# A change to a kernel

A Trainium2 kernel in Tile. Each change is traced through the code before it is run; then its result is given, and at the end why.

## The inputs

From the reference program:

~~~python
D_MODEL = 1024
BATCH = 1
SEQ = 512
DEPTH = 2
CHUNK = 64
Q_BLOCK = 128
EPS = 1e-6
ROPE_THETA = 10000.0
SB_HEAD_DIM = 64
SB_WIDTH = D_MODEL // 2
SB_HEADS = SB_WIDTH // SB_HEAD_DIM
DF_HEAD_DIM = 64
DF_WIDTH = D_MODEL - SB_WIDTH
DF_HEADS = DF_WIDTH // (2 * DF_HEAD_DIM)
MIX_WIDTH = SB_WIDTH + DF_WIDTH
PROJ_WIDTH = 3 * SB_WIDTH + 3 * DF_WIDTH
D_FF = 4 * D_MODEL
kernel_name = "hybrid_stickbreak_diffattn_sqrelu"
_drawn_inputs = setup_inputs
def setup_inputs(seed: int = 0) -> dict:
    key = jax.random.key(seed)
    ks = jax.random.split(key, 14)
    f32 = jnp.float32
    out_scale = (2.0 * DEPTH) ** -0.5
    x = jax.random.normal(ks[0], (BATCH, SEQ, D_MODEL), f32)
    w_in = jax.random.normal(ks[1], (DEPTH, D_MODEL, PROJ_WIDTH), f32) * D_MODEL ** -0.5
    w_o = jax.random.normal(ks[2], (DEPTH, MIX_WIDTH, D_MODEL), f32) * (MIX_WIDTH ** -0.5) * out_scale
    attn_norm = 1.0 + 0.02 * jax.random.normal(ks[3], (DEPTH, D_MODEL), f32)
    subln_norm = 1.0 + 0.02 * jax.random.normal(ks[4], (DEPTH, 2 * DF_HEAD_DIM), f32)
    lam_q1 = 0.1 * jax.random.normal(ks[5], (DEPTH, DF_HEAD_DIM), f32)
    lam_k1 = 0.1 * jax.random.normal(ks[6], (DEPTH, DF_HEAD_DIM), f32)
    lam_q2 = 0.1 * jax.random.normal(ks[7], (DEPTH, DF_HEAD_DIM), f32)
    lam_k2 = 0.1 * jax.random.normal(ks[8], (DEPTH, DF_HEAD_DIM), f32)
    mlp_norm = 1.0 + 0.02 * jax.random.normal(ks[9], (DEPTH, D_MODEL), f32)
    w_ff1 = jax.random.normal(ks[10], (DEPTH, D_MODEL, D_FF), f32) * D_MODEL ** -0.5
    w_ff2 = jax.random.normal(ks[11], (DEPTH, D_FF, D_MODEL), f32) * (D_FF ** -0.5) * out_scale
    final_norm = 1.0 + 0.02 * jax.random.normal(ks[12], (D_MODEL,), f32)
    return {"x": x, "w_in": w_in, "w_o": w_o, "attn_norm": attn_norm,
            "subln_norm": subln_norm, "lam_q1": lam_q1, "lam_k1": lam_k1,
            "lam_q2": lam_q2, "lam_k2": lam_k2, "mlp_norm": mlp_norm,
            "w_ff1": w_ff1, "w_ff2": w_ff2, "final_norm": final_norm}
def setup_inputs(seed=0):
    import zlib
    import numpy as np
    out = dict(_drawn_inputs(seed))
    spreads = {}
    factors = {'attn_norm': 4.3, 'subln_norm': 8.0, 'mlp_norm': 3.566, 'final_norm': 2.888}
    for name, (base, spread) in spreads.items():
        noise = np.random.default_rng([zlib.crc32(name.encode()), seed]).standard_normal(out[name].shape)
        drawn = base * np.exp(spread * noise) if base else spread * noise
        out[name] = __import__('jax').numpy.asarray(drawn.astype(out[name].dtype))
    for name, factor in factors.items():
        out[name] = (out[name] * factor).astype(out[name].dtype)
    return out
~~~

## The kernel

This version passes the check below. Parts that the changes do not touch are left out, as marked.

~~~python
import math
from contextlib import ExitStack
import concourse.bass as bass
import concourse.tile as tile
from concourse import mybir
from concourse.masks import make_identity
from concourse._compat import with_exitstack
F32 = mybir.dt.float32
F32R = mybir.dt.float32r
BF16 = mybir.dt.bfloat16
AF = mybir.ActivationFunctionType
ALU = mybir.AluOpType
AX = mybir.AxisListType
PSUM = bass.MemoryType.PSUM
P = 128
S = 512
D = 1024
L = 2
FF = 4096
KC = D // P
FC = FF // P
GROUPS = 4
GP = FC // GROUPS // 2
EPS = 1e-6
SCALE = 0.125
NEG = -1.0e30
MMC = 0.000422
ORDER = ("d0", "w0", "d1", "w1", "d2", "w2", "d3", "w3", "s0", "u0", "s1", "u1", "s2", "u2", "s3", "u3")
LAG2, LAG3, KSB = 2, 3, 7
MTB = 1
TB = 5
RST = 2
WARM = 10
RA, RB, DLY_V = (21, 20), (32, 31), 3.5
MAN = ()
_CTX = {}
DLY_R, DLY_D, DLY_S = 3.5, 8.0, 6.0
TAIL, ATT, DENSE, CAP = 6.0, 54.0, 145.0, 0.1
FORMS = ("11", "x3", "x2", "22", "x1", "21", "x4")
SIDE = {"11": 0, "x4": 1, "21": 2, "x3": 3, "x1": 4, "x2": 5, "22": 6}
HOME = {"11": 0, "x1": 0, "x3": 1, "x2": 1, "x4": 1, "22": 2, "21": 2}
CAME = (4, 5, 6, 7, 0, 1, 2, 3)
QUADS = ("11", "12", "22", "21")
SBQ, SBK, SBV, DFQ, DFK, DFV = (i * 512 for i in range(6))
def _unit_list():
    units = []
    def qk(l, cq, ck, b):
        units.append(("p", l, cq + b * P))
        units.append(("p", l, ck + b * P))
# ... lines 50 to 69 left out
_UNITS = _unit_list()
_RING = [i for i, u in enumerate(_UNITS) if u[0] != "f"]
_SLOT = {u: n for n, u in enumerate(_RING)}
_QUAD = [(l, g, q, c) for l in range(L) for g in range(GROUPS) for c in range(GP // 2) for q in QUADS]
class _Weights:
    def __init__(self, nc, dram, rawp, splp):
        self.nc, self.dram, self.rawp = nc, dram, rawp
        self.loaded = self.split = self.used = self.turn = 0
        self.raw, self.tiles, self.home, self.then = {}, {}, {}, {}
        self.depth = 3
        self.pools = [splp]
        self.owner = {}
    def load(self, n):
        while self.loaded < min(n, len(_RING)):
            i = _RING[self.loaded]
            t = self.rawp.tile([P, 1024], F32, tag="raw", name=f"raw{i}")
            self.nc.sync.dma_start(t, self.dram[self.loaded])
            self.raw[i] = t
            self.loaded += 1
    def split_part(self, i, a, b):
# ... lines 90 to 92 left out
        if i not in self.tiles:
# ... lines 94 to 96 left out
            hi = self.pools[k // 2].tile([P, 1024], F32R, tag="whi", name=f"whi{i}")
            lo = self.pools[k // 2].tile([P, 1024], F32R, tag="wlo", name=f"wlo{i}")
# ... lines 99 to 102 left out
        self.last = h, nc.vector.tensor_tensor(
            out=lo[:, a:b], in0=raw[:, a:b], in1=hi[:, a:b].bitcast(F32), op=ALU.subtract)
    def spot(self, i):
        n = 2 * len(self.pools) if _UNITS[i][0] in "1f" else 2
        return self.turn % n if self.turn < n else 0
    def do_split(self, n, ahead=None):
        while self.split < min(n, len(_UNITS)):
            i = self.split
# ... lines 111 to 122 left out
            for fn in self.then.pop(i, ()):
                fn()
    def next(self, kind, alone=False):
        i = self.used
        assert _UNITS[i][0] in kind
        self.used += 1
        if i > 0 and not alone:
            self.do_split(i + 2 * len(self.pools), i)
        return self.tiles.pop(i)
@with_exitstack
def trunk(ctx, tc, xT, w, w2, gains, gfin, lamv, cos, sin, out):
    nc = tc.nc
    cp = ctx.enter_context(tc.tile_pool(name="cp", bufs=1))
    wraw = ctx.enter_context(tc.tile_pool(name="wraw", bufs=3))
    wspl = ctx.enter_context(tc.tile_pool(name="wspl", bufs=2))
    ps = ctx.enter_context(tc.tile_pool(name="ps", bufs=2, space=PSUM))
    banks = {"t": 2, "mm": 2, "s": 3, "o": 1}
    turn = [0]
    def bank(tag, name):
        if tag == "any":
            tag = ("mm", "s", "s", "mm", "s")[turn[0] % 5]
            turn[0] += 1
        return ps.tile([P, 512], F32, tag=tag, name=name, bufs=banks[tag])
    if MAN:
        ctx.enter_context(tc.manual_schedule(engines={getattr(mybir.EngineType, e) for e in MAN}))
    W = _Weights(nc, w, wraw, wspl)
    cp.tile([P, 96], F32, tag="lead", name="lead")
    x = cp.tile([P, KC, S], F32, tag="x", name="x")
    h_hi = cp.tile([P, KC, S], F32R, tag="h_hi", name="h_hi")
    h_lo = cp.tile([P, KC, S], F32R, tag="h_lo", name="h_lo")
    ssq = cp.tile([P, S], F32, tag="ssq", name="ssq")
    rbc = cp.tile([P, S], F32, tag="rbc", name="rbc")
    cos_t = cp.tile([P, S], F32, tag="cos", name="cos_t")
    sin_t = cp.tile([P, S], F32, tag="sin", name="sin_t")
    edge = cp.tile([P, S], F32, tag="edge", name="edge")
    ident = edge[:, 384:512]
    lam_sm = cp.tile([P, L, 2], F32, tag="lamsm", name="lam_sm")
    lam_ex = cp.tile([P, L, 2], F32, tag="lamex", name="lam_ex")
    g_all = cp.tile([P, 42], F32, tag="g", name="g_all")
    nc.scalar.dma_start(g_all, gains)
    raws = [wraw.tile([P, 1024], F32, tag="raw", name=f"raw{i}") for i in range(2)]
# ... lines 164 to 172 left out
    ones = cp.tile([P, 1], F32, tag="ones", name="ones")
    nc.vector.memset(ones, 1.0)
    mhalf = cp.tile([P, 4], F32, tag="mhalf", name="mhalf")
    nc.vector.memset(mhalf, -0.5)
    nc.gpsimd.memset(edge[:, 0:384], 0.0)
    prime = cp.tile([P, 1], F32, tag="prime", name="prime")
# ... lines 179 to 183 left out
    def gcol(which, l, c):
        i = {"attn": l * 8, "mlp": 16 + l * 8, "final": 32, "sub": 40 + l}[which] + c
        return g_all[:, i : i + 1]
    nlam = cp.tile([P, L], F32, tag="nlam", name="nlam")
    gsub = cp.tile([P, L], F32, tag="gsub", name="gsub")
    rcol = cp.tile([P, 4], F32, tag="rcol", name="rcol")
    ms = cp.tile([P, 4], F32, tag="ms", name="ms")
    chi = cp.tile([P, 4], F32R, tag="chi", name="chi")
    clo = cp.tile([P, 4], F32, tag="clo", name="clo")
    ones_r = cp.tile([P, 1], F32R, tag="onesr", name="ones_r")
    nc.vector.memset(ones_r.bitcast(F32), 1.0)
    fin = cp.tile([P, 24], F32, tag="fin", name="fin")
    cp.tile([P, 88], F32, tag="trail", name="trail")
    def split(hi, lo, src):
        nc.scalar.activation(hi, src, AF.Copy)
        nc.vector.tensor_tensor(out=lo, in0=src, in1=hi.bitcast(F32), op=ALU.subtract)
    def make_h(c, g):
        a = nc.scalar.activation(h_hi[:, c, :], x[:, c, :], AF.Copy, scale=g)
        return a, nc.vector.scalar_tensor_tensor(
            out=h_lo[:, c, :], in0=x[:, c, :], scalar=g, in1=h_hi[:, c, :].bitcast(F32),
            op0=ALU.mult, op1=ALU.subtract)
    def add_sq(c, first, sqt, eng=nc.gpsimd):
        if first:
            return nc.scalar.activation(ssq, x[:, c, :], AF.Square), None
        sq = sqt("sq")
        s = nc.scalar.activation(sq, x[:, c, :], AF.Square)
        return s, eng.tensor_tensor(out=ssq, in0=ssq, in1=sq, op=ALU.add)
    def behind(a, b):
        tc.add_manual_dep(a.ins, b.ins.name, mybir.DependencyInfo(
            mybir.DependencyClass.NoSync, mybir.DependencyReason.DATA), reason="order")
    def rms_a(src, inv_n, col, name, eng, dgt, floor=None):
        pt = bank("t", "rs_" + name)
        if RST and eng is not nc.gpsimd or RST == 2:
            for j in range(4):
                nc.tensor.transpose(pt[:, j * P : (j + 1) * P], src[:, j * P : (j + 1) * P], ident)
            nc.vector.tensor_reduce(out=ms, in_=pt.rearrange("p (j f) -> p j f", j=4), axis=AX.X, op=ALU.add)
            if floor is None:
                nc.vector.tensor_scalar(out=ms, in0=ms, scalar1=inv_n, scalar2=EPS, op0=ALU.mult, op1=ALU.add)
            else:
                nc.vector.scalar_tensor_tensor(
                    out=ms, in0=ms, scalar=inv_n, in1=floor, op0=ALU.mult, op1=ALU.add)
        else:
            for j in range(4):
                nc.tensor.matmul(pt[:, j : j + 1], src[:, j * P : (j + 1) * P], ones, start=True, stop=True)
            nc.vector.tensor_scalar(out=ms, in0=pt[:, 0:4], scalar1=inv_n, scalar2=EPS, op0=ALU.mult, op1=ALU.add)
        nc.gpsimd.tensor_tensor(out=col, in0=ms, in1=mhalf, op=ALU.pow)
        nc.vector.tensor_copy(chi, col)
        nc.vector.tensor_sub(clo, col, chi.bitcast(F32))
        dg_hi, dg_lo = dgt("dgh" + name), dgt("dgl" + name)
        idb = ident.unsqueeze(1).to_broadcast([P, 4, P])
        eng.tensor_mul(
            dg_hi.rearrange("p (j t) -> p j t", j=4), idb, chi.bitcast(F32).unsqueeze(2).to_broadcast([P, 4, P]))
        eng.tensor_mul(
            dg_lo.rearrange("p (j t) -> p j t", j=4), idb, clo.unsqueeze(2).to_broadcast([P, 4, P]))
        return dg_hi, dg_lo
    def rms_b(bc, name, dg, tag="t"):
        dg_hi, dg_lo = dg
        pb = bank(tag, "rb_" + name)
        nc.tensor.matmul(pb, ones_r.to_broadcast([P, P]), dg_hi, start=True, stop=False)
        nc.tensor.matmul(pb, ones_r.to_broadcast([P, P]), dg_lo, start=False, stop=True)
        nc.scalar.copy(bc, pb)
    def three(pt, a, b, first, last):
        ah, al = a
        bh, bl = b
        nc.tensor.matmul(pt, ah, bh, start=first, stop=False)
        nc.tensor.matmul(pt, ah, bl, start=False, stop=False)
        nc.tensor.matmul(pt, al, bh, start=False, stop=last)
    def hpair(c):
        return h_hi[:, c, :], h_lo[:, c, :]
    def wpair(u, c, n=P):
        return u[0][:, c * n : (c + 1) * n], u[1][:, c * n : (c + 1) * n]
    def block(name, tag="mm"):
        pt = bank(tag, name)
        u = W.next("px" if name[0] == "p" else "1")
        for c in range(KC):
            three(pt, wpair(u, c), hpair(c), c == 0, c == KC - 1)
            yield pt if c == KC - 1 else None
    def constants(a2):
        nc.sync.dma_start(cos_t, cos)
        nc.sync.dma_start(sin_t, sin)
        lam_in = a2.tile([P, L * 4 * 64], F32, tag="t", name="lam_in", bufs=TB)
        nc.sync.dma_start(lam_in, lamv.partition_broadcast(P))
        lam4 = lam_in.rearrange("p (l j d) -> p l j d", l=L, j=4)
        lam_pr = a2.tile([P, L, 2, 128], F32, tag="t", name="lam_pr", bufs=TB)[:, :, :, 0:64]
        for l in range(L):
            for m in range(2):
                nc.vector.tensor_mul(lam_pr[:, l, m, :], lam4[:, l, 2 * m, :], lam4[:, l, 2 * m + 1, :])
                nc.vector.tensor_reduce(out=lam_sm[:, l, m : m + 1], in_=lam_pr[:, l, m, :], axis=AX.X, op=ALU.add)
        nc.scalar.activation(lam_ex.rearrange("p l m -> p (l m)"), lam_sm.rearrange("p l m -> p (l m)"), AF.Exp)
        for l in range(L):
# ... lines 274 to 278 left out
    for l in range(L):
        with ExitStack() as actx:
            ap_ = actx.enter_context(tc.tile_pool(name=f"at{l}", bufs=1))
            a2 = actx.enter_context(tc.tile_pool(name=f"a2{l}", bufs=2))
            a3 = actx.enter_context(tc.tile_pool(name=f"a3{l}", bufs=2))
            md_hi = ap_.tile([P, 4, S], F32R, tag="mdh", name=f"mdh{l}")
            md_lo = ap_.tile([P, 4, S], F32R, tag="mdl", name=f"mdl{l}")
            vs = ap_.tile([P, 4, 8, P], F32R, tag="vs", name=f"vs{l}")
            vd_hi = ap_.tile([P, 4, 512], F32R, tag="vdh", name=f"vdh{l}")
            vd_lo = ap_.tile([P, 4, 512], F32R, tag="vdl", name=f"vdl{l}")
            ms_hi, ms_lo = vd_hi, vd_lo
            zt = []
            for i in range(2):
                zh = ap_.tile([P, 512], F32R, tag=f"zh{i}", name=f"zh{l}_{i}")
                zl = ap_.tile([P, 512], F32R, tag=f"zl{i}", name=f"zl{l}_{i}")
                nc.gpsimd.memset(zh[:, 0:128].bitcast(F32), 0.0)
                nc.gpsimd.memset(zl[:, 0:128].bitcast(F32), 0.0)
                zt.append((zh, zl))
            zn = [0]
            def tt(name):
                return a2.tile([P, S], F32, tag="t", name=name, bufs=TB)
            def tr(name):
                return a2.tile([P, S], F32R, tag="dg", name=name)
            def parts(name):
                return a2.tile([P, 2, 2, S], F32R, tag="hl", name=name)
# ... lines 304 to 310 left out
            else:
                pts, opened = opened_by.pop()
            first = W.split
            for i in range(2):
                W.home[first + i] = tuple(
                    m[:, 2 * i : 2 * i + 2, :].rearrange("p e t -> p (e t)") for m in (md_hi, md_lo))
            if l:
                W.do_split(first + 1)
                opened = W.last
            came = CAME if l else range(KC)
            squares = [add_sq(c, n == 0, tt, nc.vector) for n, c in enumerate(came)]
            behind(squares[0][0], opened[0])
            behind(squares[1][1], opened[1])
            for a, b in zip(squares[1:], squares):
                behind(a[0], b[0])
            W.do_split(first + 1)
            if l == 0:
                behind(squares[2][0], W.last[0])
                behind(squares[2][1], W.last[1])
            W.do_split(first + 2)
            if l:
                behind(squares[4][0], W.last[0])
                behind(squares[4][1], W.last[1])
            else:
                constants(a2)
            def evict_v(pt, kind, b, which):
                t = tt(f"tv{l}{kind}{b}")
                nc.vector.tensor_mul(t, pt, rbc)
                def rest():
                    tv = bank("s" if kind == "u" else "t", f"vT{l}{kind}{b}")
                    for tb in range(4):
                        nc.tensor.transpose(tv[:, tb * P : (tb + 1) * P], t[:, tb * P : (tb + 1) * P], ident)
                    if kind == "u":
                        hi, lo = (vs[:, :, 2 * b : 2 * b + 2, a : a + 64] for a in (0, 64))
                        src = tv.rearrange("p (t h e) -> p t h e", t=4, h=2)
                    else:
                        hi, lo = (v[:, :, b * P : (b + 1) * P] for v in (vd_hi, vd_lo))
                        src = tv.rearrange("p (t e) -> p t e", t=4)
                    nc.scalar.activation(hi, src, AF.Copy)
                    nc.vector.tensor_tensor(out=lo, in0=src, in1=hi.bitcast(F32), op=ALU.subtract)
                    ready[("vs" if kind == "u" else "vd", b)] = clock[0] + 1.5
# ... lines 352 to 358 left out
            def defer(delay, fn):
                later.append((clock[0] + delay, fn))
                later.sort(key=lambda e: e[0])
            def stack_tiles(kind, b, which):
                nm = f"{l}{kind}{b}{which}"
                out = [a2.tile([P, 2, S], F32R, tag="st" + which, name="st" + nm)]
                if which == "k":
                    out.append(a2.tile([P, 2, S], F32R, tag="kl", name="kl" + nm))
                stacks[(kind, b, which)] = out
                return out
            def move(dst, src):
                nc.sync.dma_start(dst.bitcast(F32), src.bitcast(F32))
            def evict_s(pt, kind, b, which):
                nm = f"{l}{kind}{b}{which}"
# ... lines 373 to 387 left out
                if which == "k":
                    ready[(kind, b)] = clock[0] + DLY_S
            def evict_d(pt, kind, b, which):
                nm = f"{l}{kind}{b}{which}"
                u, v = tt("u" + nm), tt("v" + nm)
                nc.vector.tensor_mul(u, pt, cos_t)
                nc.vector.tensor_mul(v, pt, sin_t)
                if which == "q":
                    heads[("x", b)] = (u, v)
                    return
                u1, v1 = heads.pop(("x", b))
                def rest():
                    nc.gpsimd.tensor_sub(u1, u1, v)
                    nc.gpsimd.tensor_add(v1, v1, u)
                    q, = stack_tiles(kind, b, "q")
                    k = stack_tiles(kind, b, "k")
                    hl = parts("hl" + nm)
                    for j, o in enumerate((u1, v1)):
                        split(hl[:, 0, j, :], hl[:, 1, j, :], o)
                        to = slice(64 * j, 64 * j + 64)
                        for m in range(2):
                            rq = slice(32 * m, 32 * m + 32)
                            rk = slice(64 + 32 * m, 64 + 32 * m + 32)
                            move(q[to, m, :], hl[rq, :, j, :])
                            for half in range(2):
                                move(k[half][to, m, :], hl[rk, half, j, :].unsqueeze(1).to_broadcast([32, 2, S]))
                    ready[(kind, b)] = clock[0] + DLY_D
                defer(DLY_R, rest)
            def scores(pt, st, m, i):
                wd = P * (i + 1)
                wp = max(wd, 256)
                q = st["q"][0]
                k, kl = st["k"]
                qs = slice(i * P, (i + 1) * P)
                nc.tensor.matmul(pt[:, 0:wp], q[:, m, qs], k[:, m, 0:wp], start=True, stop=False)
                nc.tensor.matmul(pt[:, 0:wp], q[:, m, qs], kl[:, m, 0:wp], start=False, stop=True)
            def s1_sb(u):
                b, m, half = u["b"], u["m"], u["half"]
                st = {w: stacks[("s", b, w)] for w in "qk"}
                u["w"] = []
                for i in (2 * half, 2 * half + 1):
# ... lines 429 to 432 left out
                    keep = a2.tile([P, S], F32, tag="ks", name="keep" + nm, bufs=KSB)
                    sig = a2.tile([P, S], F32, tag="ks", name="sig" + nm, bufs=KSB)
                    C = a3.tile([P, S + 1], F32, tag="C", name="C" + nm)
                    nc.scalar.activation(keep[:, 0:wd], pt[:, 0:wd], AF.Sigmoid, scale=-1.0)
                    ends["sig"] = nc.scalar.activation(sig[:, 0:wd], pt[:, 0:wd], AF.Sigmoid)
                    nc.gpsimd.memset(C[:, wd : wd + 1], 0.0)
                    nc.vector.tensor_tensor_scan(
                        out=C[:, 0:wd][:, ::-1], data0=keep[:, 0:wd][:, ::-1], data1=edge[:, S - wd : S][:, ::-1],
                        initial=0.0, op0=ALU.mult, op1=ALU.add)
                    nc.gpsimd.tensor_mul(sig[:, 0:wd], sig[:, 0:wd], C[:, 1 : wd + 1])
                    u["w"].append(sig)
                    yield max(wd, 256) * 2 * MMC
            def s1_df(u):
# ... lines 446 to 448 left out
                if half == 0:
                    tops[b] = a3.tile([P, 4], F32, tag="top", name=f"top{l}{b}", bufs=3)
                top = tops[b]
                for i in (2 * half, 2 * half + 1):
                    wd = P * (i + 1)
                    nm = f"{l}d{b}{i}"
                    sm = a3.tile([P, 5], F32, tag="sm", name="sm" + nm, bufs=4)
                    sums = (top[:, i : i + 1], sm[:, 2:3])
                    pr = []
                    both = bank("s", f"S{nm}") if wd <= 256 else None
                    for m in range(2):
                        pt = bank("s", f"S{nm}{m}") if both is None else both[:, 256 * m : 256 * m + 256]
                        scores(pt, st, m, i)
                        p = a2.tile([P, S], F32, tag="ks", name=f"p{nm}{m}", bufs=KSB)
                        if both is None:
                            nc.vector.memset(pt[0:64, wd - 64 : wd], NEG)
                            nc.vector.tensor_reduce(
                                out=sm[:, m : m + 1], in_=pt[:, 0:wd], axis=AX.X, op=ALU.max, negate=True)
                        elif m == 1:
                            nc.vector.memset(both.rearrange("p (m k) -> p m k", m=2)[0:64, :, wd - 64 : wd], NEG)
                            nc.vector.tensor_reduce(
                                out=sm[:, 0:2], in_=both.rearrange("p (m k) -> p m k", m=2)[:, :, 0:wd],
                                axis=AX.X, op=ALU.max, negate=True)
                        pr.append((p, pt))
                        if both is None or m == 1:
                            for mm, (pp, ss) in enumerate(pr):
                                if both is None and mm < m:
                                    continue
                                ends["exp"] = nc.scalar.activation(
                                    pp[:, 0:wd], ss[:, 0:wd], AF.Exp, bias=sm[:, mm : mm + 1],
                                    accum_out=sums[mm])
                        if m == 0 and both is None:
                            yield max(wd, 256) * 2 * MMC
                    pr = [pp for pp, _ in pr]
# ... lines 483 to 486 left out
                    nc.vector.scalar_tensor_tensor(
                        out=pr[0][:, 0:wd], in0=pr[1][:, 0:wd], scalar=sm[:, 4:5], in1=pr[0][:, 0:wd],
                        op0=ALU.mult, op1=ALU.add)
                    u["w"].append(pr[0])
                    yield max(wd, 256) * (2 if both is None else 4) * MMC
            def table(fn, last):
                a = nc.scalar.activation(prime, mhalf[:, 0:1], fn)
                behind(a, last)
            def s2(u):
                half = u["half"]
                nm = f"{l}{u['kind']}{u['b']}{u['m']}{half}"
                u["wT"] = {}
                for bk in range(half + 1):
# ... lines 500 to 512 left out
                    else:
                        zh = a2.tile([P, 512], F32R, tag="fh", name="fh" + nm, bufs=1)
                        zl = a2.tile([P, 512], F32R, tag="fl", name="fl" + nm, bufs=1)
# ... lines 516 to 523 left out
            def s3(u):
# ... lines 525 to 530 left out
                for kb in range(n):
                    wh, wl = u["wT"][kb]
                    if kind == "s":
                        v = vs[:, kb, 2 * b + m, :]
                        nc.tensor.matmul(o, v, wh, start=(kb == 0), stop=False)
                        nc.tensor.matmul(o, v, wl, start=False, stop=(kb == n - 1))
                    else:
                        three(o, (vd_hi[:, kb, b * P : (b + 1) * P], vd_lo[:, kb, b * P : (b + 1) * P]), (wh, wl),
                              kb == 0, kb == n - 1)
                    if kb % 2 and kb < n - 1:
                        yield 2 * 256 * (2 if kind == "s" else 3) * MMC
                if half == 1:
                    o = heads.pop(key)
                    if kind == "s":
                        if m == 0:
                            heads[("mt", b)] = a2.tile([P, S], F32, tag="mt", name=f"mt{l}{b}", bufs=MTB)
                        mt = heads[("mt", b)]
                        oc = tt(f"oc{l}{b}{m}")[0:64, :]
                        nc.scalar.copy(oc, o[64:128, :])
                        nc.vector.tensor_add(mt[64 * m : 64 * m + 64, :], o[0:64, :], oc)
                        if m == 1:
                            split(ms_hi[:, b, :], ms_lo[:, b, :], mt)
                    else:
                        os_ = a2.tile([P, S], F32, tag="mt", name=f"os{l}{b}", bufs=MTB)
# ... lines 555 to 557 left out
                        rc = a3.tile([P, 4], F32, tag="rc", name=f"rc{l}{b}")
# ... lines 559 to 570 left out
            def ok(key):
                return ready.get(key, 1e9) <= clock[0]
            late = []
            def start_norm():
                b, os_, sqo, rc = late[0]
                floor = a3.tile([P, 4], F32, tag="floor", name=f"floor{l}{b}")
                nc.vector.scalar_tensor_tensor(
                    out=floor, in0=tops[b], scalar=EPS, in1=tops[b], op0=ALU.mult, op1=ALU.mult)
                dgs[b] = rms_a(sqo, 1.0 / P, rc, f"d{l}{b}", nc.gpsimd, tr, floor)
                return 0.43
            def finish():
                b, os_, _, _ = late.pop(0)
                rb = tt(f"rb{l}{b}")
                rms_b(rb, f"d{l}{b}", dgs[b], "s")
                nc.gpsimd.tensor_mul(os_, os_, rb)
                split(md_hi[:, b, :], md_lo[:, b, :], os_)
                return 0.43
            def behind_scores(i, stage):
                n = len(units)
                if stage == 1:
                    yield start_norm()
                if 0 <= i - LAG2 < n:
                    yield from s2(units[i - LAG2])
                if stage == 2:
                    yield finish()
                if 0 <= i - LAG3 < n:
                    while not ok(("v" + units[i - LAG3]["kind"], units[i - LAG3]["b"])):
                        yield 0
                    yield from s3(units[i - LAG3])
            def attn():
                n = len(units)
                stage = 0
                for i in range(n + LAG3):
                    stage = stage + 1 if late else 0
                    rest = behind_scores(i, stage)
                    if i < n:
# ... lines 607 to 610 left out
                        for cost in front:
# ... lines 612 to 615 left out
                            while nxt == 0:
                                nxt = next(rest, None)
                                if nxt is not None:
                                    yield nxt
                    yield from rest
# ... lines 621 to 640 left out
            def dense(pts):
# ... lines 642 to 650 left out
                for item in ORDER[1:]:
                    kind, b = item[0], int(item[1])
                    for which in ("qk" if kind in "ds" else "v"):
                        name = f"p{l}{kind}{b}{which}"
                        for pt in block(name, "s" if step in (16, 24, 32) else "mm"):
# ... lines 656 to 658 left out
                            if step == RB[l]:
                                rms_b(rbc, f"a{l}", dgs["a"])
                                nc.vector.tensor_mul(cos_t, cos_t, rbc)
                                nc.vector.tensor_mul(sin_t, sin_t, rbc)
                            yield 3 * 0.216
                        held.append((pt, kind, b, which))
                        if step >= RB[l]:
                            for args in held:
# ... lines 667 to 669 left out
            at = attn()
            done = 2 * KC * 3 * 0.216 if l else 0.0
            spent = credit = 0.0
            live = True
            for cost in dense(pts if l else None):
                done += cost
                clock[0] = done + spent
                while later and later[0][0] <= clock[0]:
                    later.pop(0)[1]()
                credit = min(credit + cost * (ATT - spent) / max(DENSE - TAIL - done, 1.0), CAP)
                while live and credit > 0:
                    c = next(at, None)
                    if c is None:
                        live = False
                    elif c == 0:
                        credit = 0.0
                    else:
# ... lines 687 to 690 left out
            for c in at:
                left += c
            print("attn", l, "dense", done, "spent", spent, "left", left)
            if l < L - 1:
                table(AF.Exp, ends["sig"])
            for _ in wo(0):
                pass
        with ExitStack() as fctx:
            fp = fctx.enter_context(tc.tile_pool(name=f"ff{l}", bufs=1))
            f2 = fctx.enter_context(tc.tile_pool(name=f"f2{l}", bufs=2))
            last = l == L - 1
            y = {f: fp.tile([P, 2, 512], F32, tag="y" + f, name=f"y{f}_{l}") for f in FORMS}
            def quad(g, q, c):
                return w2[((l * GROUPS + g) * GP // 2 + c) * len(QUADS) + QUADS.index(q)]
            kept = [[fp.tile([P, 1024], F32, tag=f"q{k}{c}", name=f"q{k}{c}_{l}0") for c in range(GP // 2)] for k in range(3)]
            i0 = W.used
            def unit(g, form, c):
                return i0 + g * (2 * GP + len(FORMS) * GP // 2) + 2 * GP + FORMS.index(form) * GP // 2 + c
            def fetch(g, form, c):
                k = HOME[form]
                if g:
                    kept[k][c] = fp.tile([P, 1024], F32, tag=f"q{k}{c}", name=f"q{k}{c}_{l}{g}")
                W.raw[unit(g, form, c)] = kept[k][c]
                nc.sync.dma_start(kept[k][c], quad(g, "12" if form == "x3" else form, c))
                if form == "x3":
                    nc.gpsimd.dma_start(kept[k][c], quad(g, "22", c), accum_op=ALU.add)
            def grow(g, form, q, c):
                t = kept[HOME[form]][c]
                if q == form:
                    nc.sync.dma_start(t, quad(g, q, c))
                else:
                    nc.gpsimd.dma_start(t, quad(g, q, c), accum_op=ALU.add)
                W.raw[unit(g, form, c)] = t
            for g in range(GROUPS):
                for c in range(GP // 2):
                    for form, fn, args in (
                            ("11", grow, (g, "x1", "12", c)), ("x3", grow, (g, "x2", "11", c)),
                            ("x2", grow, (g, "x4", "21", c)), ("22", grow, (g, "21", "21", c)),
                            ("x1", fetch, (g + 1, "11", c)), ("x4", fetch, (g + 1, "x3", c)),
                            ("21", fetch, (g + 1, "22", c))):
                        if g + 1 < GROUPS or fn is grow:
                            W.then.setdefault(unit(g, form, c), []).append(lambda fn=fn, args=args: fn(*args))
            for form in ("11", "x3", "22"):
                for c in range(GP // 2):
                    fetch(0, form, c)
            W.pools.append(f2)
            def evict_u(pt, g, k, forms):
                pair, which = k // 2, k % 2
                nm = f"{l}{g}{pair}"
                if which == 0:
                    forms[pair] = (
                        fp.tile([P, 8, 256], F32, tag="F", name="F" + nm),
                        fp.tile([P, 7, 256], F32R, tag="Ah", name="Ah" + nm, bufs=GP),
                        fp.tile([P, 7, 256], F32R, tag="Al", name="Al" + nm, bufs=GP))
# ... lines 745 to 748 left out
                if which == 0:
                    split(hi[:, 0, :], lo[:, 0, :], F[:, 1, :])
                    return
                split(hi[:, 1:3, :], lo[:, 1:3, :], F[:, 2:4, :])
                nc.vector.tensor_tensor(
                    out=F[:, 4:6, :], in0=F[:, 1:3, :], in1=F[:, 0:1, :].to_broadcast([P, 2, 256]), op=ALU.subtract)
                for o, i, j in ((6, 5, 1), (7, 6, 3)):
                    nc.vector.scalar_tensor_tensor(
                        out=F[:, o, :], in0=F[:, i, :], scalar=-1.0, in1=F[:, j, :], op0=ALU.mult, op1=ALU.subtract)
                split(hi[:, 3:7, :], lo[:, 3:7, :], F[:, 4:8, :])
            fresh = set(FORMS) - ({"21", "22", "x1", "x4"} if last else set())
            home = {(1, 0): "21", (1, 1): "22", (0, 0): "x4", (0, 1): "x3"}
            def place(tb, j):
                return y[home[(tb // 2, j)]][:, tb % 2, :]
            def gather(form, banks_, rs=(0, 1)):
                for r in rs:
                    o = y[form][:, r, :]
                    if form in fresh:
                        nc.scalar.copy(o, banks_[r])
                    else:
                        nc.vector.tensor_add(o, o, banks_[r])
                if 1 in rs:
                    fresh.discard(form)
            def join(to, by):
                nc.vector.tensor_add(y[to], y[to], y[by])
            def merge(to, by):
                nc.gpsimd.dma_start(
                    y[to].rearrange("p a t -> p (a t)"), y[by].rearrange("p a t -> p (a t)"), accum_op=ALU.add)
            def forth(tb, j):
                pt = bank("t", f"xT{tb}{j}")
                for k in range(4):
                    nc.tensor.transpose(pt[:, k * P : (k + 1) * P], x[:, 4 * j + k, tb * P : (tb + 1) * P], ident)
                if j == 0:
                    nc.scalar.copy(place(tb, j), pt)
                elif tb < 2:
                    nc.scalar.activation(y["x1"][:, tb, :], pt, AF.Copy, scale=-1.0)
                else:
                    nc.vector.scalar_tensor_tensor(
                        out=place(tb, j), in0=pt, scalar=-1.0, in1=y["x1"][:, tb - 2, :], op0=ALU.mult, op1=ALU.subtract)
            def back(c):
                pt = bank("t", f"yT{l}{c}")
                for tb in range(4):
                    nc.tensor.transpose(pt[:, tb * P : (tb + 1) * P], place(tb, c // 4)[:, c % 4 * P : (c % 4 + 1) * P], ident)
                nc.vector.tensor_tensor(
                    out=x[:, c, :], in0=x[:, c, :], in1=pt, op=ALU.add if c < 4 else ALU.subtract)
                return make_h(c, gcol("attn", l + 1, c))
            def square(tb, j):
                nc.scalar.activation(
                    ft(f"junk{tb}{j}"), place(tb, j), AF.Square, accum_out=fin[:, 4 * tb + 4 + j : 4 * tb + 5 + j])
            def root(tb):
                m = [fin[:, 4 * tb + 4 + n : 4 * tb + 5 + n] for n in range(4)]
                nc.vector.tensor_scalar(out=m[2], in0=m[0], scalar1=m[1], scalar2=D * EPS, op0=ALU.add, op1=ALU.add)
                nc.gpsimd.tensor_tensor(out=m[3], in0=m[2], in1=mhalf[:, 0:1], op=ALU.pow)
            def weigh(tb, j):
                o = place(tb, j)
                nc.vector.tensor_mul(o, o, (cos_t, sin_t)[j])
            def store(tb, j, weighed, eng=nc.sync):
                o = place(tb, j)
                r = fin[:, 4 * tb + 7 : 4 * tb + 8]
                if weighed:
                    nc.scalar.activation(o, o, AF.Copy, scale=r)
                else:
                    nc.vector.scalar_tensor_tensor(
                        out=o, in0=o, scalar=r, in1=(cos_t, sin_t)[j], op0=ALU.mult, op1=ALU.mult)
                eng.dma_start(out[tb, :, 512 * j : 512 * j + 512], o)
            spare = []
            def ft(name):
                if len(spare) < 4:
                    spare.append(None)
                    if len(spare) == 1:
                        spare[0] = fp.tile([P, 8, 256], F32, tag="F", name=f"spare{l}")
                n = turn[0] = turn[0] + 1
                return spare[0][:, 2 * (n % 4) : 2 * (n % 4) + 2, :].rearrange("p a t -> p (a t)")
            def diagonals():
                f = fp.tile([P, 4, S], F32R, tag="F", name=f"diag{l}")
                parts_ = iter((f[:, 0, :], f[:, 1, :]))
                return lambda name: next(parts_)
            for g in range(GROUPS):
                forms = {}
                end = g == GROUPS - 1
                if g == 1:
                    if not last:
                        nc.sync.dma_start(cos_t, cos)
                        nc.sync.dma_start(sin_t, sin)
                    else:
                        nc.sync.dma_start(cos_t, gfin[0:512].partition_broadcast(P))
                        nc.sync.dma_start(sin_t, gfin[512:1024].partition_broadcast(P))
                if g == 2 and last:
                    nc.scalar.activation(cos_t, cos_t, AF.Copy, scale=math.sqrt(D))
                    nc.scalar.activation(sin_t, sin_t, AF.Copy, scale=-math.sqrt(D))
                waiting = []
                for k in range(2 * GP):
                    for n, pt in enumerate(block(f"f{l}_{g}_{k}", "any")):
                        if (g, k, n) == (0, 0, 6):
                            dg = rms_a(ssq, 1.0 / D, rcol, f"m{l}", nc.vector, diagonals())
                        if (g, k, n) == (0, 2, 4):
                            rms_b(rbc, f"m{l}", dg)
                    waiting.append((pt, k))
                    if g == 0 and k < 2:
                        continue
                    for one, i in waiting:
                        evict_u(one, g, i, forms)
                    waiting = []
                    if last and g == 0:
                        for tb in (2 * (k % 2), 2 * (k % 2) + 1) if k > 3 else ():
                            forth(tb, 1 - k // 6)
                for f, form in enumerate(FORMS):
                    to = [bank((("s", "s"), ("s", "o"), ("mm", "mm"))[f % 3][r], f"{form}{l}{g}{r}") for r in range(2)]
                    work = [(c, i, r) for c in range(GP // 2) for i in range(2) for r in range(2)]
                    tail = end and form == "x4"
                    if tail and last:
                        work.sort(key=lambda e: e[2])
                    held = {}
                    for n, (c, i, r) in enumerate(work):
                        if c not in held:
                            held[c] = W.next("f")
                        u = held[c]
                        _, hi, lo = forms[2 * c + i]
                        rs = slice(r * P, r * P + P)
                        mine = [m for m, e in enumerate(work) if e[2] == r]
                        three(to[r], (hi[:, SIDE[form], rs], lo[:, SIDE[form], rs]), wpair(u, i, 512),
                              n == mine[0], n == mine[-1])
                        if tail and last and n == 3:
                            gather("x4", to, (0,))
                            square(0, 0)
                            for tb in (2, 3):
                                root(tb)
                            weigh(2, 0)
                            root(0)
                            for j in (1, 0):
                                store(2, j, True)
                        if end and not last and (form, n) in (("21", 5), ("21", 7), ("x4", 1), ("x4", 3)):
                            h = back({"21": 4, "x4": 6}[form] + (n % 4 == 3))
                    if tail:
                        break
                    gather(form, to)
                    if not end:
                        continue
                    if form == "11":
                        merge("x2", "11")
                        merge("21", "11")
                    elif form == "x3":
                        merge("x4", "x3")
                    elif form == "x2":
                        merge("x3", "x2")
                        merge("x4", "x2")
                    elif form == "22":
                        join("22", "x2")
                    elif form == "x1":
                        join("x3", "x1")
                        join("22", "x1")
                        if last:
                            for tb in (0, 1, 2, 3):
                                square(tb, 1)
                            for tb in (0, 1):
                                weigh(tb, 1)
                    elif form == "21" and last:
                        for tb in (2, 3):
                            square(tb, 0)
                        for tb in (2, 3):
                            weigh(tb, 1)
            if last:
                gather("x4", to, (1,))
                store(3, 1, True)
                square(1, 0)
                store(0, 0, False)
                root(1)
                store(3, 0, False)
                store(0, 1, True)
                store(1, 0, False)
                store(1, 1, True, nc.scalar)
            else:
                W.pools.pop()
                us = [W.next("x", i == 1) for i in range(2)]
                pts = [bank("mm", f"p{l + 1}{i}") for i in range(2)]
                gather("x4", to)
                for n, c in enumerate(CAME):
                    if n in (3, 5):
                        for c_ in (n - 3, n - 2):
                            h = back(c_)
                    for i in range(2):
                        three(pts[i], wpair(us[i], c), hpair(c), n == 0, c == CAME[-1])
                opened_by.append((pts, h))
def _layout(inputs):
    import numpy as np
    w_in, w_o, w1, w2 = (np.asarray(inputs[k]) for k in ("w_in", "w_o", "w_ff1", "w_ff2"))
    wu = np.zeros((len(_RING), P, 1024), np.float32)
    for i, n in enumerate(_RING):
        u = _UNITS[n]
        kind, l = u[0], u[1]
        if kind == "p":
            blk = w_in[l, :, u[2] : u[2] + P]
        elif kind == "x":
            c = [cb + P * u[2] + 64 * m + 32 * u[3] for cb in (DFQ, DFK) for m in range(2)]
            blk = np.concatenate([w_in[l, :, a : a + 32] for a in c], 1)
        elif kind == "o":
            blk = w_o[l, 512 * u[2] : 512 * u[2] + 512, 256 * u[3] : 256 * u[3] + 256]
        else:
# ... lines 947 to 961 left out
    inv = (1.0 / (np.float32(10000.0) ** (np.arange(0, 64, 2, dtype=np.float32) / np.float32(64)))).astype(np.float32)
    ang = (np.arange(S, dtype=np.float32)[None, :] * inv[:, None]).astype(np.float64)
    cs, sn_ = np.cos(ang).astype(np.float32), np.sin(ang).astype(np.float32)
    return {
        "xT": xT,
        "w": wu,
# ... lines 968 to 974 left out
def kernel(**inputs):
# ... lines 976 to 979 left out
    from concourse.bass_utils import run_bass_kernel_spmd as _run
    nc = _bacc.Bacc("TRN2", target_bir_lowering=False, num_devices=1, dynamic_dma_scratch_size=1024)
    laid = _layout(inputs)
    arrays, args = {}, []
    for name, a in laid.items():
        arrays[f"in_{name}"] = a
        args.append(nc.dram_tensor(f"in_{name}", a.shape, _mybir.dt.from_np(a.dtype), kind="ExternalInput").ap())
    args.append(nc.dram_tensor("out_xT", (4, P, D), F32, kind="ExternalOutput").ap())
    with _tile.TileContext(nc, **_CTX) as tc:
        trunk(tc, *args)
    r = _run(nc, [arrays], core_ids=[0])
    return _np.ascontiguousarray(r.results[0]["out_xT"]).reshape(1, S, D)
~~~

## The check

Each version is built for the chip and then run in the instruction-level simulator with its race detector on. The run must end, and the outputs must be finite and agree with the reference within bounds. A version can fail by a data race, a semaphore race, a deadlock, NaN or inf, wrong values, a read of memory that it has not written, or a refusal by the build. The simulator fills memory that was never written with NaN and refuses most reads of bytes that still belong to an earlier tile. Tile gives a tile its slot at its first write; tiles of one tag take their slots in the order in which the code first writes them, while other ready work may be reordered; a deadlock over slots is found when the kernel is built. The race detector takes semaphore waits and drains, with what follows from them, as order. Queue order serves between TensorE's matmuls and transposes, except in the row-tile case below; on another engine it does not order a compute instruction's write after an earlier compute instruction's read, whatever the distance. It also counts as data races, when nothing orders them, two engines on one PSUM bank and 32-partition quadrant, reads included; two matmuls from different row tiles of one tiling mode into one bank and quadrant; and two Pool instructions in which different Q7 cores both read or both write the same 16 partitions, the cores being counted from each operand's start partition. A wait on an engine's compute instruction covers its earlier compute instructions. Most reads of SBUF or PSUM bytes last written under another tensor's name are refused, padding included.

## Change 1, to the kernel above

~~~diff
--- before.py
+++ after.py
@@ -397,8 +397,8 @@
                     return
                 u1, v1 = heads.pop(("x", b))
                 def rest():
-                    nc.gpsimd.tensor_sub(u1, u1, v)
-                    nc.gpsimd.tensor_add(v1, v1, u)
+                    nc.vector.tensor_sub(u1, u1, v)
+                    nc.vector.tensor_add(v1, v1, u)
                     q, = stack_tiles(kind, b, "q")
                     k = stack_tiles(kind, b, "k")
                     hl = parts("hl" + nm)
@@ -764,11 +764,12 @@
                 for r in rs:
                     o = y[form][:, r, :]
                     if form in fresh:
-                        nc.scalar.copy(o, banks_[r])
+                        done = nc.scalar.copy(o, banks_[r])
                     else:
-                        nc.vector.tensor_add(o, o, banks_[r])
+                        done = nc.vector.tensor_add(o, o, banks_[r])
                 if 1 in rs:
                     fresh.discard(form)
+                return done
             def join(to, by):
                 nc.vector.tensor_add(y[to], y[to], y[by])
             def merge(to, by):
@@ -793,24 +794,30 @@
                     out=x[:, c, :], in0=x[:, c, :], in1=pt, op=ALU.add if c < 4 else ALU.subtract)
                 return make_h(c, gcol("attn", l + 1, c))
             def square(tb, j):
-                nc.scalar.activation(
+                return nc.scalar.activation(
                     ft(f"junk{tb}{j}"), place(tb, j), AF.Square, accum_out=fin[:, 4 * tb + 4 + j : 4 * tb + 5 + j])
             def root(tb):
                 m = [fin[:, 4 * tb + 4 + n : 4 * tb + 5 + n] for n in range(4)]
-                nc.vector.tensor_scalar(out=m[2], in0=m[0], scalar1=m[1], scalar2=D * EPS, op0=ALU.add, op1=ALU.add)
+                s = nc.vector.tensor_scalar(
+                    out=m[2], in0=m[0], scalar1=m[1], scalar2=D * EPS, op0=ALU.add, op1=ALU.add)
                 nc.gpsimd.tensor_tensor(out=m[3], in0=m[2], in1=mhalf[:, 0:1], op=ALU.pow)
+                return s
             def weigh(tb, j):
                 o = place(tb, j)
-                nc.vector.tensor_mul(o, o, (cos_t, sin_t)[j])
-            def store(tb, j, weighed, eng=nc.sync):
+                return nc.vector.tensor_mul(o, o, (cos_t, sin_t)[j])
+            def store(tb, j, weighed):
                 o = place(tb, j)
                 r = fin[:, 4 * tb + 7 : 4 * tb + 8]
                 if weighed:
-                    nc.scalar.activation(o, o, AF.Copy, scale=r)
+                    done = nc.scalar.activation(o, o, AF.Copy, scale=r)
                 else:
-                    nc.vector.scalar_tensor_tensor(
+                    done = nc.vector.scalar_tensor_tensor(
                         out=o, in0=o, scalar=r, in1=(cos_t, sin_t)[j], op0=ALU.mult, op1=ALU.mult)
-                eng.dma_start(out[tb, :, 512 * j : 512 * j + 512], o)
+                (nc.scalar if weighed else nc.sync).dma_start(out[tb, :, 512 * j : 512 * j + 512], o)
+                return done
+            def in_order(*steps):
+                for p, q in zip(steps[1:], steps):
+                    behind(p, q)
             spare = []
             def ft(name):
                 if len(spare) < 4:
@@ -839,7 +846,7 @@
                 waiting = []
                 for k in range(2 * GP):
                     for n, pt in enumerate(block(f"f{l}_{g}_{k}", "any")):
-                        if (g, k, n) == (0, 0, 6):
+                        if (g, k, n) == (0, 1, 0):
                             dg = rms_a(ssq, 1.0 / D, rcol, f"m{l}", nc.vector, diagonals())
                         if (g, k, n) == (0, 2, 4):
                             rms_b(rbc, f"m{l}", dg)
@@ -869,14 +876,10 @@
                         three(to[r], (hi[:, SIDE[form], rs], lo[:, SIDE[form], rs]), wpair(u, i, 512),
                               n == mine[0], n == mine[-1])
                         if tail and last and n == 3:
-                            gather("x4", to, (0,))
-                            square(0, 0)
-                            for tb in (2, 3):
-                                root(tb)
-                            weigh(2, 0)
-                            root(0)
-                            for j in (1, 0):
-                                store(2, j, True)
+                            first = [gather("x4", to, (0,))]
+                            squares = [square(tb, 0) for tb in (2, 3, 0)]
+                            first += [weigh(2, 1), root(2), root(3), weigh(3, 1), root(0)]
+                            squares.append(store(2, 1, True))
                         if end and not last and (form, n) in (("21", 5), ("21", 7), ("x4", 1), ("x4", 3)):
                             h = back({"21": 4, "x4": 6}[form] + (n % 4 == 3))
                     if tail:
@@ -902,21 +905,12 @@
                                 square(tb, 1)
                             for tb in (0, 1):
                                 weigh(tb, 1)
-                    elif form == "21" and last:
-                        for tb in (2, 3):
-                            square(tb, 0)
-                        for tb in (2, 3):
-                            weigh(tb, 1)
             if last:
-                gather("x4", to, (1,))
-                store(3, 1, True)
-                square(1, 0)
-                store(0, 0, False)
-                root(1)
-                store(3, 0, False)
-                store(0, 1, True)
-                store(1, 0, False)
-                store(1, 1, True, nc.scalar)
+                first += [gather("x4", to, (1,)), store(0, 0, False), None, store(2, 0, False)]
+                squares += [square(1, 0), store(3, 1, True), store(0, 1, True)]
+                first[-2] = root(1)
+                in_order(*first, store(1, 0, False), store(3, 0, False))
+                in_order(*squares, store(1, 1, True))
             else:
                 W.pools.pop()
                 us = [W.next("x", i == 1) for i in range(2)]
~~~

### Trace

1. The hunks, in order.
   - `evict_d.rest`: the subtract and add on `u1`, `v1` move from gpsimd to vector (SBUF tag "t").
   - `gather`, `square`, `root`, `weigh` and `store` return an instruction. `store` loses `eng` and picks the scalar queue if weighed, else sync. `in_order` is new and calls `behind`.
   - `rms_a` of the MLP moves from (0,0,6) to (0,1,0): one "t" bank, tag "F".
   - At x4's n == 3: new steps on `y["21"]`, `y["22"]`, `fin` and `sin_t`.
   - The block after "21" is removed.
   - The final stores are reordered and chained.

2. `nc.vector.tensor_sub(u1, u1, v)`: `u1` and `v` are [128, 512] F32 SBUF tiles from `tt`, all starting at partition 0. Two SBUF inputs in the same quadrant are legal on VectorE, and the in-place pattern is identical element for element. Could the move stall on "t" slots? The subtract depends only on two vector multiplies traced before it, and the add likewise. Neither waits on a later writer of "t", so no slot cycle arises. The readers are the `split` calls on scalar and vector; Tile orders them by their data dependencies.

3. `rms_a` at (0,1,0). `block` takes a bank, calls `W.next`, issues the three matmuls for c = 0, then yields; `rms_a` is traced there.
   - Does its result still come before its use? `rms_b` is at (0,2,4), a later block: yes.
   - Is the "F" order kept? The diag tile is first written in `rms_a`. The first `evict_u` comes after block k = 2 (`if g == 0 and k < 2: continue`), and `rms_b` has read diag by then. The order stays diag, then F.
   - Can the extra `W.next` ahead of it lock the queues? It requests splits up to i + 4 units. With two pools of two slots, unit i+3 reuses the slot of unit i-1, whose block is fully traced. The body of `do_split` is left out.
   - The transposes go into a "t" bank while the open group sits in an "mm" or "s" bank, so no accumulation bits are shared; the PSUM page of the Trainium skill confines a clear to the one bank written. The tensor queue waits on `ssq`, which comes from the output projection and not from an MLP block. No cycle.

4. Which tiles the tail touches. `home` gives place(0 or 1, 0) = x4, place(0 or 1, 1) = x3, place(2 or 3, 0) = 21, place(2 or 3, 1) = 22. GP = 32/4/2 = 4, so `work` has 8 entries; sorted by r, n = 0..3 are r = 0, and n == 3 closes that group. `gather("x4", to, (0,))` reads to[0]; to[1] is another "s" bank, so the later r = 1 matmuls do not meet that read in one bank.

5. Are all values formed once, in the right order?
   - j = 1 squares run after form x1 for all four tb, before any weighing of those tiles: weigh(0,1) and weigh(1,1) there, weigh(2,1) and weigh(3,1) now at x4.
   - j = 0 squares: 2 and 3 read y["21"] after its gather, 0 after the r = 0 gather, 1 after the r = 1 gather.
   - Roots 2, 3, 0 and 1 are each traced after both their squares.
   - Stores: (2,1), (3,1), (0,1), (1,1) weighed; (0,0), (2,0), (1,0), (3,0) not weighed. Eight outputs, once each. The old weigh(2,0) is gone, and store(2,0,False) now applies `cos_t` itself.
   - The sign of j = 1 tiles goes with `sin_t`, scaled by -sqrt(D), through `weigh`.

6. Does `first[-2] = root(1)` fill the right place? After `+=`, the last four items are gather r1, store00, None, store20; index -2 is None. The vector chain is: gather r0, weigh21, root2, root3, weigh31, root0, gather r1, store00, root1, store20, store10, store30. The scalar chain is: sq20, sq30, sq00, store21, sq10, store31, store01, store11.
   - Is each member on its chain's engine? x4 is taken out of `fresh` when `last`, so `gather` takes the `nc.vector.tensor_add` branch. `root` returns its vector step, not the pow. `store` returns the activation if weighed, else the vector operation. Every edge stays within one engine.

7. Does a data edge close a cycle across the chains?
   - root2 and root3 wait for sq20 and sq30, which lead the scalar chain.
   - root0 waits for sq00, which waits for gather r0, the head of the vector chain.
   - store21 waits for weigh21 and for root2's pow; both precede root0 or need nothing after it.
   - sq10 waits for gather r1, which is after root0, and root0 needs only sq00.
   - root1 waits for sq10, which is behind store21, already satisfied.
   - store11 and store10 wait for root1's pow.
   
   A full order exists: gather r0, weigh21, sq20, sq30, sq00, root2, root3, weigh31, root0, store21, gather r1, store00, sq10, root1, store20, and so on.

8. store20 is traced before root1 but chained behind it. Is a backward edge accepted, and does a data edge oppose it? store20 reads `fin` column 15 and writes y["21"][:, 0]; root1 uses `fin` columns 8 to 11 on vector and gpsimd. No bytes overlap, so nothing forces store20 first. The printed code already has such an edge: `behind(squares[2][0], W.last[0])` names a split traced after the square.

9. NoSync edges carry no semaphore. Does any adjacent pair also need data sync? gather r1 writes x4's half 1, store00 uses half 0. The roots use separate `fin` columns; sq20, sq30 and sq00 take successive junk slots of four. store00 and sq10 touch different halves of x4. No adjacent pair shares bytes, so no needed wait can be replaced by a mere order. True dependencies, such as sq20 before store20's overwrite or sq10 before store10, remain tracked by Tile.

10. Queue use: four weighed stores issue DMAs from the scalar queue. The DMA page of the Trainium skill allows plain copies from ACT. Each waits for its own activation, and the eight `out` slices are disjoint. Names: `first`, `squares` and `done` are rebound only after their earlier uses; `done` inside the helpers is local. No caller still passes `eng`.

11. Weighing: no fault was found. The riskiest new access is store20's chaining behind the later-traced root1. It is closed by `first[-2] = root(1)` landing between unrelated `fin` columns, with the same kind of edge already present on `squares[2]`. What remains open is scheduler behaviour with the added edges. The forecast is a pass.

Verdict before the run: it passes the check (chance of passing: 88 in 100).

### Result

The version passed the check. It also gave the right result on a Trainium2 chip.

## Why change 1 passed

A near version read memory that it had not written, or went out of bounds:

~~~text
RuntimeError: Attempt to read data for sbuf tensor fin_130 (id: 30) accessed memory that's uninitialized
~~~

From that version to this one:

~~~diff
--- before.py
+++ after.py
@@ -877,6 +877,8 @@
                               n == mine[0], n == mine[-1])
                         if tail and last and n == 3:
-                            first = [gather("x4", to, (0,)), weigh(2, 1), root(2), root(3), weigh(3, 1), root(0)]
-                            squares = [square(2, 0), square(3, 0), square(0, 0), store(2, 1, True)]
+                            first = [gather("x4", to, (0,))]
+                            squares = [square(tb, 0) for tb in (2, 3, 0)]
+                            first += [weigh(2, 1), root(2), root(3), weigh(3, 1), root(0)]
+                            squares.append(store(2, 1, True))
                         if end and not last and (form, n) in (("21", 5), ("21", 7), ("x4", 1), ("x4", 3)):
                             h = back({"21": 4, "x4": 6}[form] + (n % 4 == 3))
~~~

The place most easily broken is the column of `fin` that a root reads. `root(tb)` reads `m[0]` and `m[1]`, columns 4·tb+4 and 4·tb+5, and `square(tb, j)` writes column 4·tb+4+j through `accum_out`. Tile takes its data dependencies from the accesses in the order in which the code makes them, so a root must be written after both of its squares. A later `behind` edge only orders.

In this version `squares = [square(tb, 0) for tb in (2, 3, 0)]` stands before `root(2), root(3)` and `root(0)`. The j = 1 columns were written after form "x1". `root(1)` comes after `square(1, 0)`, which is why `first` holds `None` until `first[-2] = root(1)`.

The near version evaluated `root(2), root(3)` and `root(0)` in the list before the line with `square(2, 0), square(3, 0), square(0, 0)`. Each root then read a j = 0 column, 12, 16 or 4, with no earlier writer to wait for. The message names `fin_130` as uninitialized; it does not name the instruction, so the first such reader is likely `root(2)` on column 12. The two list lines are the only difference between the versions.

The chained edges also close no cycle: each `behind` pair lies on one engine, and a full order of both chains exists.

The trace in hindsight. The forecast was right. Step 5 decided it: "Roots 2, 3, 0 and 1 are each traced after both their squares", the property that the near version lacks. Step 7 then gave an order that satisfies both chains.

Step 11 placed the main risk elsewhere, on `store20` behind the later `root1`; the near version's run shows that square before root was the sharper one. That is a matter of weight, not a false statement.

One sentence of step 9 is too wide: "No adjacent pair shares bytes" is not true of `store20`, `store10` and `store30`, which follow one another in the vector chain and all read `cos_t`. They only read it, so no wait is needed and the conclusion of step 9 stands. Recounted: `work` has 4/2 · 2 · 2 = 8 entries, `first[-2]` is the `None`, `fin` column 15 belongs to tb = 2 and columns 8 to 11 to tb = 1.

The pass settles the open doubt about the backward edge and the added edges. Step 3 rested partly on the left-out `do_split`.

To carry over. When calls that emit instructions are gathered into lists to be chained, check that the Python evaluation order still puts each writer (here a square's `accum_out`) before its reader, because an ordering edge added afterwards does not make a read depend on a write that the code issues later.
